# A change to a kernel

A Trainium2 kernel in raw Bass. Each change is traced through the code before it is run; then its result is given, and at the end why.

## The inputs

From the reference program:

~~~python
D_MODEL = 1024
BATCH = 1
SEQ = 256
DEPTH = 2
DEC_BATCH = 8
DEC_SEQ = 1
PAST_LEN = 2048
PAGE_SIZE = 128
N_HEADS = 4
HEAD_DIM = 64
GROUP_W = N_HEADS * HEAD_DIM
A_Q_LORA = 256
A_KV_LORA = 128
A_NOPE = 64
A_ROPE = 32
A_V = HEAD_DIM
ROPE_THETA = 10000.0
B_PATTERNS = ((128, 1), (512, 4), (2048, 16))
B_WIN_MAX = 2048
C_DK = HEAD_DIM
C_DV = HEAD_DIM
D_DK = 128
D_DV = HEAD_DIM
CHUNK = 64
Q_BLOCK = 128
D_FF = 2816
EPS = 1e-6
NEG_BIG = -1e30
MLA_SCALE = 1.0 / math.sqrt(A_NOPE + A_ROPE)
B_SCALE = 1.0 / math.sqrt(HEAD_DIM)
IN_WIDTHS = (A_Q_LORA, A_KV_LORA, A_ROPE,
             GROUP_W, GROUP_W, GROUP_W,
             N_HEADS * C_DK, N_HEADS * C_DK, N_HEADS * C_DV, N_HEADS, N_HEADS, N_HEADS * C_DV,
             N_HEADS * D_DK, N_HEADS * D_DK, N_HEADS * D_DV, N_HEADS * D_DV)
N_IN = sum(IN_WIDTHS)
kernel_name = 'hybrid_mla_dilated_mlstm_hgrn2_step'
~~~

The reference program's inputs, by name, type and shape:

~~~text
x_prompt: float32 [1, 256, 1024]
x_sample: float32 [8, 1, 1024]
cache_mla_latent: float32 [2, 160, 128, 128]
cache_mla_krope: float32 [2, 160, 128, 32]
cache_swa_k: float32 [2, 8, 2048, 4, 64]
cache_swa_v: float32 [2, 8, 2048, 4, 64]
state_mlstm_C: float32 [2, 8, 4, 64, 64]
state_mlstm_n: float32 [2, 8, 4, 64]
state_mlstm_m: float32 [2, 8, 4]
state_hgrn_S: float32 [2, 8, 4, 128, 64]
page_table: int32 [8, 16]
g_ffn1: float32 [2, 1024]
w1_gate: float32 [2, 1024, 2816]
w1_up: float32 [2, 1024, 2816]
w1_down: float32 [2, 2816, 1024]
g_mix: float32 [2, 1024]
w_in: float32 [2, 1024, 3752]
a_gq: float32 [2, 256]
a_wuq: float32 [2, 256, 384]
a_gqn: float32 [2, 64]
a_gqr: float32 [2, 32]
a_gkv: float32 [2, 128]
a_gkr: float32 [2, 32]
a_wukv: float32 [2, 128, 512]
a_gkn: float32 [2, 64]
b_gq: float32 [2, 64]
b_gk: float32 [2, 64]
c_bi: float32 [2, 4]
c_bf: float32 [2, 4]
c_gout: float32 [2, 256]
d_lb_logits: float32 [2, 512]
d_gout: float32 [2, 256]
w_out: float32 [2, 1024, 1024]
g_ffn2: float32 [2, 1024]
w2_gate: float32 [2, 1024, 2816]
w2_up: float32 [2, 1024, 2816]
w2_down: float32 [2, 2816, 1024]
~~~

## The kernel

This version passes the check below. Parts that the changes do not touch are left out, as marked.

~~~python
import concourse.bass as bass
from concourse import mybir
from contextlib import ExitStack
D_MODEL, SEQ, DEPTH, DEC, PAST, PAGE = 1024, 256, 2, 8, 2048, 128
H, HD, GW = 4, 64, 256
QL, KVL, NOPE, ROPE, DK = 256, 128, 64, 32, 128
D_FF, EPS = 2816, 1e-6
PATTERNS = ((128, 1), (512, 4), (2048, 16))
P = 128
NT = SEQ + DEC
KC = D_MODEL // P
FT = D_FF // P
BLK = 3
ROWS = (P, P, DEC)
QKW = NOPE + ROPE
PAGES = PAST // PAGE
NPAT = len(PATTERNS)
# ... lines 18 to 25 left out
SLABS = [(0, W_B, CQ), (BQ, 2 * GW, BQ), (BV, GW, BV), (MQ, 2 * GW, MQ), (MV, GW + 2 * H, MV),
# ... lines 27 to 32 left out
RING = 3
# ... lines 34 to 51 left out
K_SIN = K_COS + BLK * ROPE // 2
K_N = K_SIN + BLK * ROPE // 2
X_MQ, X_MK, X_MV, X_DI, X_CO, X_DG, X_QD, X_F, X_K, X_I, X_LF = 0, 64, 128, 192, 256, 320, 384, 512, 640, 768, 769
X_N = 770
A_SCALE, B_SCALE, M_SCALE, D_SCALE = (NOPE + ROPE) ** -0.5, HD ** -0.5, HD ** -0.5, DK ** -0.5
# ... lines 57 to 63 stand in the diff
N_SCRATCH = 11
CREDIT = 2
OUT_CREDIT = 3
RMAX = bass.bass_isa.ReduceOp.max
def tickets():
    out = []
    for n, (_, _, col) in enumerate(SLABS):
# ... lines 71 to 79 left out
def build(nc, t):
    f32 = mybir.dt.float32
    ACT, ALU, AX = mybir.ActivationFunctionType, mybir.AluOpType, mybir.AxisListType
    MUL, ADD, SUB, MAX, MIN = ALU.mult, ALU.add, ALU.subtract, ALU.max, ALU.min
    ctx = ExitStack()
    with ctx:
# ... lines 86 to 88 left out
        def sem(name):
            if name not in made:
                made[name] = ctx.enter_context(nc.semaphore(name))
            return made[name]
# ... lines 93 to 96 left out
        TM = sb("TM", [P, BLK, TMW])
# ... lines 98 to 116 left out
        sg = sb("sg", [P, 2, NT])
        st = sb("st", [P, 3 * 12])
        rs = sb("rs", [P, 3 * 12])
        rp = sb("rp", [P, 4, BLK * H * ROPE // 2])
# ... lines 121 to 135 left out
        sst = sb("sst", [P, 10])
        decs = sb("decs", [P, 5, (PAGES + 1) * H])
        SB = sb("SB", [P, DEC, NPAT, H])
        jq = sb("jq", [P, 2 * 16 + 3 * 32])
        nst = sb("nst", [P, 16])
        red = sb("red", [P, 2 * HD + 1])
# ... lines 142 to 144 left out
        U = sb("U", [P, 8968])
        def cut(buf, at, *shape):
            n = 1
            for d in shape:
                n *= d
            v = buf[:, at:at + n]
            if len(shape) == 1:
                return v
            names = "abcd"[:len(shape)]
            return v.rearrange("p (" + " ".join(names) + ") -> p " + " ".join(names), **dict(zip(names[1:], shape[1:])))
        actf = act_T[:, :, :].rearrange("p f t -> p (f t)")
# ... lines 156 to 160 left out
        S = cut(U, 4096, H, 3 * P)
# ... lines 162 to 185 left out
        SM = cut(U, 7168, 3, H, DK)
        sqo = cut(U, 3072, 2, 2 * H, HD)
        QD = cut(actf, 0, H, NT)
        FD = cut(actf, H * NT, H, NT)
        KD = cut(actf, 2 * H * NT, H, NT)
        E1 = cut(actf, 3 * H * NT, H, NT)
        D1 = cut(actf, 4 * H * NT, H, NT)
        E1g = cut(actf, 3 * H * NT, BLK, 2 * GW)
        E1v = cut(actf, 3 * H * NT, H, SEQ)
# ... lines 195 to 207 stand in the diff
        Qbc = cut(U, 6144, DEC, GW)
        SI = cut(U, 8192, X_N)
        KB = cut(hf, 0, K_SLOTS, NPAT, GW)
        qm = cut(hf, 0, DEC, GW)
        prod = cut(actf, 3072, NPAT, GW)
        dtmp = bsum[:, 0:2, :, :].rearrange("p a b h -> p a (b h)")
        lsum = mxs[:, 0, :]
        STC = cut(actf, 0, 16, HD)
        STD = cut(actf, 1024, 32, HD)
        OUTER = cut(actf, 3072, 32, HD)
        ps = [ctx.enter_context(nc.psum_tensor(f"bank{i}", [P, 512], f32)) for i in range(8)]
        def bank(i, rows, *shape):
            return cut(ps[i], 0, *shape)[0:rows]
        ident = cst[:, K_ID:K_ID + P]
        Lmask = cut(cst, K_LV, len(LEVELS) - 1, P)
# ... lines 223 to 236 stand in the diff
            eng.wait_ge(loaded[n % RING], (l * (LAYER_SLABS // RING) + more + (n // RING + 1)) * 32)
        def settled(eng):
            eng.sem_inc(sem("settled"), 1)
        block = ctx.enter_context(nc.Block())
        @block.sync
        def _(sp):
            sp.dma_start(pages[:, :], t["page_table"]).then_inc(sem("page_table_loaded"), 16)
            for b in range(2):
                sp.dma_start(xin[:, b, :], t["x_prompt"][0, b * P:(b + 1) * P, :]).then_inc(sem("x_loaded"), 16)
            sp.dma_start(xin[0:DEC, 2, :], t["x_sample"].rearrange("b s d -> (b s) d")).then_inc(sem("x_loaded"), 16)
            for dst, name in ((cst, "constants"), (gcols, "g_col"), (lbx, "lb_col"), (cbias, "c_bias")):
                sp.dma_start(dst[:], t[name]).then_inc(sem("constants_loaded"), 16)
            def ffn(l, f, n0):
                gate, up, down = (t[f"w{f + 1}_{x}"][bass.ds(l, 1)].rearrange("a (c p) n -> p (a c) n", p=P)
                                  for x in ("gate", "up", "down"))
                def gate_up(j, n):
                    dst = ring[:, n % RING, :].rearrange("p (g c n) -> p g c n", g=2, c=KC)
                    sp.dma_start(dst[:, 0], gate[:, :, bass.ds(j * (2 * P), 2 * P)]).then_inc(loaded[n % RING], 16)
                    sp.dma_start(dst[:, 1], up[:, :, bass.ds(j * (2 * P), 2 * P)]).then_inc(loaded[n % RING], 16)
                def down_tile(m, n):
                    dst = ring[:, n % RING, 0:FT * P].rearrange("p (c n) -> p c n", c=FT)
# ... lines 258 to 261 left out
                for j in range(RING):
                    if f == 0:
                        sp.wait_ge(sem("stream_out"), outs + j - 2)
                    else:
                        sp.wait_ge(sem("stream_out"), outs - KC + (OUT_SLABS[j][0] + OUT_SLABS[j][1]))
                    gate_up(j, n0 + j)
                with sp.Fori(1, NG // RING) as i:
                    for r in range(RING):
                        sp.wait_ge(sem("gate_up_out"), tiles + i * (2 * RING) + (2 * r + 2 - 2 * RING))
                        gate_up(i * RING + r, n0 + r)
                for j in range(NG // RING * RING, NG):
                    sp.wait_ge(sem("gate_up_out"), tiles + 2 * (j - RING + 1))
                    gate_up(j, n0 + j)
                for m in range(ND):
                    if m < RING:
                        sp.wait_ge(sem("gate_up_out"), tiles + 2 * (NG + m - RING + 1))
                    else:
                        sp.wait_ge(sem("stream_out"), outs + (m - RING + 1))
                    down_tile(m, n0 + NG + m)
            with sp.Fori(0, DEPTH) as l:
                ffn(l, 0, 0)
                w_in = t["w_in"][bass.ds(l, 1)].rearrange("a (c p) n -> p (a c) n", p=P)
                w_out = t["w_out"][bass.ds(l, 1)].rearrange("a (c p) n -> p (a c) n", p=P)
                def halves(src, c, w, n):
                    dst = ring[:, n % RING, 0:KC * w].rearrange("p (c n) -> p c n", c=KC)
                    for k in range(0, KC, KC // 2):
                        sp.dma_start(dst[:, k:k + KC // 2], src[:, k:k + KC // 2, c:c + w]).then_inc(loaded[n % RING], 16)
                def sample_pages(b, cache, dst, done):
                    src = t[cache][bass.ds(l, 1)].rearrange("a g p c -> p (a g) c")
                    settled(sp)
                    with sp.Fori(0, PAGES) as i:
                        page = sp.value_load(pages[0:1, bass.ds(i + b * PAGES, 1)], min_val=0, max_val=src.shape[1] - 1)
                        sp.dma_start(dst[:, bass.ds(i, 1), :], src[:, bass.ds(page, 1), :]).then_inc(done, 16)
                sp.wait_ge(sem("page_table_loaded"), 16)
                for i, (c, w, _) in enumerate(SLABS):
                    if i < RING:
                        sp.wait_ge(sem("stream_out"), l * (3 * KC) + (KC - RING + i + 1 + OUT_CREDIT))
                    else:
                        sp.wait_ge(sem("w_in_out"), l * NTK + ends[i - RING])
                    halves(w_in, c, w, FFN_SLABS + i)
# ... lines 302 to 331 stand in the diff
            sp.dma_start(t["y_sample"].rearrange("b s d -> (b s) d"), xin[0:DEC, 2, :]).then_inc(sem("y_stored"), 16)
            sp.wait_ge(sem("y_stored"), 32)
        @block.gpsimd
        def _(pool):
# ... lines 336 to 339 left out
            def shift(l, f):
                n = (PAST - 1) * GW
                for b in range(DEC // 2):
                    pool.wait_ge(sem("ffn_tiles"), l * (2 * FT) + (f * FT + 5 * b + 1 + CREDIT))
                    for x in ("k", "v"):
                        src = t[f"cache_swa_{x}"][bass.ds(l, 1)].rearrange("a b t w -> (a b) (t w)")
                        dst = t[f"s_swa_{x}"][bass.ds(l, 1)].rearrange("a b t w -> (a b) (t w)")
                        i = f * (DEC // 2) + b
# ... lines 348 to 353 stand in the diff
                pool.dma_start(wuq[:, :, :], t["a_wuq"][bass.ds(l, 1)].rearrange("a (c p) n -> p (a c) n", p=P))\
                    .then_inc(sem("small_loaded"), 16)
                pool.dma_start(wukv[:, :, :], t["a_wukv"][bass.ds(l, 1)].rearrange("a p (h n) -> p (a h) n", h=H))\
# ... lines 357 to 359 left out
                for name, c, w in (("mla_latent", CKV, KVL), ("mla_krope", CKR, ROPE), ("swa_k", BK, GW), ("swa_v", BV, GW)):
                    pool.dma_start(t["p_" + name][bass.ds(l, 1)].rearrange("a (b p) w -> p (a b) w", p=P),
                                   TM[:, 0:2, c:c + w]).then_inc(sem("rows_stored"), 16)
                    dst = t["s_" + name][bass.ds(l, 1)]
                    if name[0:3] == "mla":
                        dst = dst.rearrange("a b w -> (a b) w")
                    else:
                        dst = dst[:, :, PAST - 1:PAST, :].rearrange("a b t w -> (a b) (t w)")
                    pool.dma_start(dst, TM[0:DEC, 2, c:c + w]).then_inc(sem("rows_stored"), 16)
                pool.wait_ge(sem("mlstm_state"), l + 1)
                pool.dma_start(t["p_mlstm_C"][bass.ds(l, 1)].rearrange("a h k v -> k (a h) v"), CGS[0:HD, :, 0:HD])\
                    .then_inc(sem("prompt_states_stored"), 16)
                pool.dma_start(t["p_mlstm_n"][bass.ds(l, 1)].rearrange("a h k -> k (a h)").unsqueeze(2),
                               CGS[0:HD, :, HD:HD + 1], allow_slow_non_contiguous=True).then_inc(sem("prompt_states_stored"), 16)
                pool.dma_start(t["p_mlstm_m"][bass.ds(l, 1)].rearrange("a (h o) -> (a h) o", o=1),
                               CG[0:H, 7, SEQ - 1:SEQ]).then_inc(sem("prompt_states_stored"), 16)
                pool.wait_ge(sem("hgrn_state"), l + 1)
                pool.dma_start(t["p_hgrn_S"][bass.ds(l, 1)].rearrange("a h k v -> k (a h) v"), DGS)\
                    .then_inc(sem("prompt_states_stored"), 16)
                scr = t["scratch"][bass.ds(l, 1)].rearrange("a b h x -> (a b) h x")
                for g in range(4):
                    pool.dma_start(scr[:, :, g * HD:(g + 1) * HD],
                                   TM[0:DEC, 2, MQ + g * GW:MQ + (g + 1) * GW].rearrange("b (h d) -> b h d", h=H))\
                        .then_inc(sem("scratch_stored"), 16)
                for x, c in ((X_CO, GATE), (X_DG, GATE + GW)):
                    pool.dma_start(scr[:, :, x:x + HD], TM[0:DEC, 2, c:c + GW].rearrange("b (h d) -> b h d", h=H))\
                        .then_inc(sem("scratch_stored"), 16)
                for g in range(3):
                    pool.dma_start(scr[:, :, X_QD + g * DK:X_QD + (g + 1) * DK], SM[0:DEC, g])\
                        .then_inc(sem("scratch_stored"), 16)
                for g in range(2):
                    pool.dma_start(scr[:, :, X_I + g:X_I + g + 1], gTs[:, g, :].unsqueeze(2), allow_slow_non_contiguous=True)\
                        .then_inc(sem("scratch_stored"), 16)
                def rotary_keys(b):
                    kropes = t["cache_mla_krope"][bass.ds(l, 1)].rearrange("a g p c -> p (a g) c")
# ... lines 395 to 401 stand in the diff
                pool.wait_ge(sem("prompt_states_stored"), (l + 1) * 16 * N_PSTATE)
                for b in range(DEC):
                    if b + KR_SP < DEC:
                        rotary_keys(b + KR_SP)
# ... lines 406 to 424 stand in the diff
                    pool.dma_start(t["s_mlstm_C"][bass.ds(l, 1)].rearrange(
                        "a b h k v -> (a b h) k v")[:, 16 * j:16 * j + 16, :], STC[rows]).then_inc(sem("sample_states_stored"), 16)
                    pool.dma_start(t["s_mlstm_n"][bass.ds(l, 1)].rearrange(
                        "a b h k -> (a b h) k")[:, 16 * j:16 * j + 16], nst[rows]).then_inc(sem("sample_states_stored"), 16)
                    pool.dma_start(t["s_hgrn_S"][bass.ds(l, 1)].rearrange(
                        "a b h k v -> (a b h) k v")[:, 32 * j:32 * j + 32, :], STD[rows]).then_inc(sem("sample_states_stored"), 16)
                pool.dma_start(t["s_mlstm_m"][bass.ds(l, 1)].rearrange("a b (h o) -> (a b h) o", o=1),
                               sst[0:32, 3:4]).then_inc(sem("sample_states_stored"), 16)
                pool.wait_ge(sem("window_max"), l + 1)
                settled(pool)
                pool.partition_all_reduce(wmx[:, 2, :], wmx[:, 0, :], P, RMAX)\
                    .then_inc(sem("window_max_all"), 1)
                pool.wait_ge(sem("mixer_done"), l + 1)
# ... lines 438 to 440 left out
            pool.wait_ge(sem("prompt_states_stored"), DEPTH * N_PSTATE * 16)
            pool.wait_ge(sem("sample_states_stored"), DEPTH * N_SSTATE * 16)
        @block.scalar
        def _(act):
# ... lines 445 to 447 left out
            act.activation(lbs[:, :, 0:H], lbs[:, :, H:2 * H], ACT.Exp).then_inc(sem("lb_exp"), 1)
# ... lines 449 to 465 left out
            def copy_out(l, first, last):
                for k in range(first, last):
                    n, kind, i = TICKETS[k]
                    act.wait_ge(sem("w_in_out"), l * NTK + (k + 1))
                    if kind == "rows":
                        w = GW if n == 4 else SLABS[n][1]
                        dst, src = TM[0:ROWS[i], i, SLABS[n][2]:SLABS[n][2] + w], bank(k % 4, ROWS[i], w)
                    elif kind == "gate":
                        dst, src = sg[0:H, i, :], bank(k % 4, H, NT)
                    else:
                        dst, src = (QD if n == 6 else FD)[:, i, :], bank(k % 4, P, NT)
# ... lines 477 to 483 left out
            with act.Fori(0, DEPTH) as l:
# ... lines 485 to 521 left out
                for j in range(4):
                    rows = slice(32 * j, 32 * j + 32)
# ... lines 524 to 558 left out
                act.activation(D1[:, :, :], QD[:, :, :], ACT.Exp, scale=-1.0).then_inc(sem("dgates_exp"), 1)
                act.wait_ge(sem("forget_ready"), l + 1)
                act.activation(D1[:, :, :], FD[:, :, :], ACT.Ln).then_inc(sem("forget_log"), 1)
                for i, half in enumerate(LEVELS):
                    act.wait_ge(sem("level_diff"), l * len(LEVELS) + (i + 1))
                    if half > 1:
                        dv, ev = (v.rearrange("p h (n r s) -> p (h n) r s", r=2, s=half) for v in (D1v, E1v))
                        act.activation(ev[:, :, 0, :], dv[:, :, 0, :], ACT.Exp, scale=-1.0)
                        act.activation(ev[:, :, 1, :], dv[:, :, 1, :], ACT.Exp).then_inc(sem("level_exp"), 1)
                    else:
                        act.activation(E1v, D1v, ACT.Exp)
                        act.activation(E2[:, :, :], D1v, ACT.Exp, scale=-1.0).then_inc(sem("level_exp"), 1)
# ... lines 571 to 579 left out
                last.then_inc(sem("end_copied"), 1)
                act.wait_ge(sem("squares3"), l + 1)
                inverse_roots(rs, st, [(0, 16, HD)]).then_inc(sem("roots3"), 1)
                for i in range(4):
                    act.wait_ge(sem("mixed_out"), l * 4 + (i + 1))
                    act.copy(o_T[:, 4 + i, 0:SEQ], bank(4 + i, P, SEQ)).then_inc(sem("mixed_turned"), 1)
                def copy_pages(b, c):
                    act.wait_ge(sem("lat_turned"), (l * DEC + b) * 4 + (c + 1))
                    act.copy(latT[:, 4 * c:4 * c + 4, :], bank(c % 2, P, 4, P)).then_inc(sem("lat_copied"), 1)
                copy_pages(0, 0)
                for b in range(DEC):
                    for c in range(4):
# ... lines 592 to 595 left out
                        if c == 2:
                            act.wait_ge(sem("kr_turned"), l * DEC + (b + 1))
                            act.copy(krT, bank(2, P, 4 * P)).then_inc(sem("kr_copied"), 1)
                        for g in range(4 * c, 4 * c + 4):
                            n = (l * DEC + b) * PAGES + g
                            act.wait_ge(sem("page_out"), n + 1)
                            act.activation(SQ[:, g % 4, :], bank(4 + g % 4, P, GW), ACT.Square).then_inc(sem("page_squared"), 1)
                    act.wait_ge(sem("page_taken"), (l * DEC + b + 1) * PAGES)
# ... lines 604 to 609 stand in the diff
                last.then_inc(sem("oA_copied"), 1)
                for i in range(4):
                    act.wait_ge(sem("q_spread"), l * 4 + (i + 1))
                    last = act.copy(Qbc[:, 2 * i:2 * i + 2, :], bank(i, P, 2, GW))
                last.then_inc(sem("q_spread_copied"), 1)
# ... lines 615 to 622 stand in the diff
                for g in range(2):
                    for h in range(H):
                        src = cut(ps[4 + g], 0, DEC, H)[0:HD, :, h]
                        last = act.copy(o_T[HD * (h % 2):HD * (h % 2) + HD, 4 + 2 * g + h // 2, SEQ:NT], src)
                last.then_inc(sem("states_copied"), 1)
                act.wait_ge(sem("window_shifted_max"), l + 1)
                act.activation(SB[:, :, :, :], SB[:, :, :, :], ACT.Exp, scale=B_SCALE)
                act.activation(wmx[:, 3, :], wmx[:, 3, :], ACT.Exp, scale=B_SCALE).then_inc(sem("window_exp"), 1)
                act.wait_ge(sem("rows_stored"), (l + 1) * 16 * N_STORE)
                act.wait_ge(sem("scratch_stored"), (l + 1) * 16 * N_SCRATCH)
                norm(l, 2)
                ffn(l, 1)
            for b in range(BLK):
                for g in range(2):
                    i = 2 * b + g
# ... lines 638 to 640 left out
        def _(dve):
            dve.memset(sqx[:, :], 0.0).then_inc(sem("ffn_tiles"), CREDIT)
            dve.memset(ssum[:, :], 0.0).then_inc(sem("stream_added"), CREDIT)
            dve.memset(sst[:, :], 0.0).then_inc(sem("stream_out"), OUT_CREDIT)
# ... lines 645 to 647 left out
            dve.tensor_tensor(lbs[:, :, H:2 * H], lbx[:, :, :], rep(lbt[:, 0, :], 1, DEPTH), SUB).then_inc(sem("lb_shifted"), 1)
# ... lines 649 to 673 left out
                                             MUL, MUL).then_inc(sem("h_ready"), 1)
# ... lines 675 to 791 left out
                    .then_inc(sem("qk_final"), 1)
# ... lines 793 to 820 left out
                dve.tensor_tensor(CG[r, 7, T], CG[r, 5, T], CG[r, 3, T], ADD).then_inc(sem("mgates_ready"), 1)
# ... lines 822 to 939 left out
                dve.tensor_tensor(ctxT[:, :, SEQ + b], t1, t0, MUL).then_inc(sem("ctx_done"), 1)
            def latent_samples(l):
                for b in range(DEC):
                    for g in range(PAGES):
                        n = (l * DEC + b) * PAGES + g
                        dve.wait_ge(sem("page_squared"), n + 1)
# ... lines 946 to 961 left out
                    dve.tensor_tensor(lmx[:, 2, :], lmx[:, 1, :], new, MAX)
                    dve.drain()
                    dve.tensor_tensor(SA[:, K:], new, lmx[:, 2, :], SUB)
                    sv = SA[:, 0:K].rearrange("p (g h) -> p g h", h=H)
                    dve.tensor_tensor(sv, sv, rep(lmx[:, 2, :], 1, PAGES), SUB).then_inc(sem("latent_shifted"), 1)
# ... lines 967 to 972 stand in the diff
                dve.tensor_tensor(qm[s], rep(TM[s, 2, BQ:BQ + GW], 1, DEC), rep(ident[s, 0:DEC], 2, GW), MUL)
                dve.tensor_tensor(prod[s, 0, :], TM[s, 2, BQ:BQ + GW], TM[s, 2, BK:BK + GW], MUL)
                dve.drain()
                dve.tensor_reduce(nst1[:, 1, :], prod[s, 0, :].rearrange("p (h d) -> p h d", h=H), AX.X, ADD)
                dve.drain()
# ... lines 978 to 1021 stand in the diff
                dve.tensor_copy(HS[:, 1, :], ps[5][r, HD + 1:2 * HD + 1])
                dve.drain()
                dve.scalar_tensor_tensor(sst[r, 4:5], sst[r, 4:5], -1.0, sst[r, 4:5], MUL, MAX)
                dve.drain()
                dve.tensor_tensor(sst[r, 4:5], sst[r, 4:5], sst[r, 9:10], MAX)
                dve.drain()
                dve.reciprocal(sst[r, 4:5], sst[r, 4:5])
# ... lines 1029 to 1040 left out
            def windows(l):
                dve.wait_ge(sem("q_spread_copied"), l + 1)
                settled(dve)
                for b in range(DEC):
                    slot = b % K_SLOTS
                    dve.drain()
                    dve.wait_ge(k_loaded[slot], (l * (DEC // K_SLOTS) + (b // K_SLOTS + 1)) * 16 * NPAT)
# ... lines 1048 to 1109 left out
        def _(pe):
            def turn(out, src, rows):
                return pe.transpose(out, src, ident[0:rows, 0:rows])
# ... lines 1113 to 1123 left out
                pe.wait_ge(sem("h_ready"), l * (3 * KC) + (2 * f + 1) * KC)
# ... lines 1125 to 1193 left out
                pe.wait_ge(sem("qk_final"), l + 1)
# ... lines 1195 to 1248 left out
                pe.wait_ge(sem("mgates_ready"), l + 1)
# ... lines 1250 to 1319 left out
            def values(l, b):
                pe.wait_ge(sem("latent_summed"), l * DEC + (b + 1))
                if b:
                    pe.wait_ge(sem("ctx_done"), l * DEC + b)
                for g in range(PAGES):
                    pe.matmul(ps[3][:, 128:132], lat(b)[:, g, :], PA[:, g * H:(g + 1) * H],
                              start=(g == 0), stop=(g == PAGES - 1))
                pe.matmul(ps[3][:, 132:136], ones[:, 0:P], lsum[:, :], start=True, stop=True).then_inc(sem("ctx_out"), 1)
            def latent_samples(l):
# ... lines 1329 to 1335 stand in the diff
                        pe.wait_ge(sem("lat_copied"), l * (DEC * 4) + (c - 1))
                    for g in range(4):
                        last = turn(bank(c % 2, P, 4, P)[:, g, :], lat(b)[:, 4 * c + g, :], P)
                    last.then_inc(sem("lat_turned"), 1)
                def rotary_scores(b):
                    pe.wait_ge(sem("kr_copied"), l * DEC + (b + 1))
                    if b:
                        pe.wait_ge(sem("ctx_done"), l * DEC + b)
                    for j in range(4):
                        last = pe.matmul(cut(ps[3], 16 * j, 4, H), krT[:, j * P:(j + 1) * P], qrb[:, b], start=True, stop=True)
                    last.then_inc(sem("kr_scores"), 1)
                turn_pages(0, 0)
                for b in range(DEC):
                    for c in range(4):
                        if c < 3:
                            turn_pages(b, c + 1)
# ... lines 1352 to 1360 stand in the diff
                            n = (l * DEC + b) * PAGES + g
                            if b or g >= 4:
                                pe.wait_ge(sem("page_taken"), n - 3)
                            pe.matmul(bank(4 + g % 4, P, GW + DEC * H), latT[:, g, :], wuk[:, :], start=True, stop=True)\
                                .then_inc(sem("page_out"), 1)
# ... lines 1366 to 1370 left out
                pe.wait_ge(sem("ctx_done"), (l + 1) * DEC)
# ... lines 1372 to 1375 left out
            def samples(l):
                s = slice(0, DEC)
# ... lines 1378 to 1381 left out
                pe.matmul(bank(6, P, DEC, H), ones[s, 0:P], nsm[:, 1], start=True, stop=True)
                for g in range(2):
# ... lines 1384 to 1390 stand in the diff
                settled(pe)
                for g in range(2):
                    last = turn(bank(4 + g, HD, 32), HS[:, g, :], 32)
# ... lines 1394 to 1396 left out
                pe.wait_ge(sem("window_v_loaded"), (l + 1) * DEC * NPAT * 16)
# ... lines 1398 to 1404 left out
            def w_out(l):
                pe.wait_ge(sem("states_copied"), l + 1)
                pe.wait_ge(sem("mixer_done"), l + 1)
                for i, (m0, k) in enumerate(OUT_SLABS):
# ... lines 1409 to 1411 left out
                    for m in range(m0, m0 + k):
                        pe.wait_ge(sem("stream_added"), l * (3 * KC) + (KC + m + 1))
# ... lines 1414 to 1421 left out
                pe.wait_ge(sem("h_ready"), l * (3 * KC) + 2 * KC)
# ... lines 1423 to 1481 left out
def kernel(**x):
# ... lines 1483 to 1511 left out
    t["scratch"] = nc.dram_tensor("scratch", (DEPTH, DEC, H, X_N), f32, kind="Internal").ap()
# ... lines 1513 to 1525 left out
~~~

## The check

Each version is built for the chip and then run in the instruction-level simulator with its race detector on. The run must end, and the outputs must be finite and agree with the reference within bounds. A version can fail by a data race, a semaphore race, a deadlock, NaN or inf, wrong values, a read of memory that it has not written, or a refusal by the build. The simulator fills memory that was never written with NaN and refuses most reads of bytes that still belong to an earlier tile. The race detector takes semaphore waits and drains, with what follows from them, as order. Queue order serves between TensorE's matmuls and transposes, except in the row-tile case below; on another engine it does not order a compute instruction's write after an earlier compute instruction's read, whatever the distance. It also counts as data races, when nothing orders them, two engines on one PSUM bank and 32-partition quadrant, reads included; two matmuls from different row tiles of one tiling mode into one bank and quadrant; and two Pool instructions in which different Q7 cores both read or both write the same 16 partitions, the cores being counted from each operand's start partition. A wait on an engine's compute instruction covers its earlier compute instructions. Most reads of SBUF or PSUM bytes last written under another tensor's name are refused, padding included.

## Change 1, to the kernel above

~~~diff
--- before.py
+++ after.py
@@ -57,7 +57,8 @@
 X_MIN = -43.0
 RING_LAT = 2 * RING
 K_SLOTS = 2
-KR_SP = 4
+KR_EARLY = 3
+KR_SP = 6
 N_STORE = 8
 N_PSTATE = 4
 N_SSTATE = 3 * 4 + 1
@@ -195,13 +196,13 @@
         D1v = cut(actf, 4 * H * NT, H, SEQ)
         CG = cut(hf, 0, KC, NT)
         latU = cut(U, 0, DEC - RING_LAT, PAGES, KVL)
-        kr = cut(U, 4096, DEC, PAGES * ROPE)
-        krT = cut(actf, 5120, 4 * P)
+        krU = cut(U, 4096, DEC - KR_EARLY, PAGES * ROPE)
+        krT = cut(U, 7680, 4 * P)
         def lat(b):
             if b >= RING_LAT:
                 return latU[:, b - RING_LAT]
             return cut(ring[:, (FFN_SLABS + len(SLABS) + b // 2) % RING, :], (b % 2) * PAGES * KVL, PAGES, KVL)
-        SQ = cut(actf, 4096, 4, GW)
+        SQ = cut(U, 6656, 4, GW)
         latT = cut(hf, 0, PAGES, P)
         num, rsk, SA, PA, ssq = (decs[:, i, :] for i in range(5))
         VB = cut(U, 0, DEC, NPAT, GW)
@@ -223,14 +224,18 @@
         selh = cut(cst, K_SELH, H, P)
         cos = cut(cst, K_COS, BLK, ROPE // 2)
         sin = cut(cst, K_SIN, BLK, ROPE // 2)
+        def kr(b):
+            if b >= KR_EARLY:
+                return krU[:, b - KR_EARLY]
+            return (cut(actf, FT * NT - PAGES * ROPE, PAGES * ROPE), rp[:, :, :].rearrange("p a n -> p (a n)")[:, 0:PAGES * ROPE],
+                    sg[:, :, :].rearrange("p a n -> p (a n)")[:, 0:PAGES * ROPE])[b]
         def rotary(b):
-            return kr[:, b, :].rearrange("p (g c) -> p g c", g=PAGES)
+            return kr(b).rearrange("p (g c) -> p g c", g=PAGES)
         def rep(ap, at, n):
             shape = list(ap.shape)
             return ap.unsqueeze(at).broadcast_to(shape[:at] + [n] + shape[at:])
         loaded = [sem(f"slot_loaded_{i}") for i in range(RING)]
-        lat_loaded = [sem(f"latent_loaded_{b}") for b in range(DEC)]
-        kr_loaded = [sem(f"rotary_keys_loaded_{b}") for b in range(DEC)]
+        pages_loaded = [sem(f"pages_loaded_{b}") for b in range(DEC)]
         k_loaded = [sem(f"window_k_loaded_{i}") for i in range(K_SLOTS)]
         ends = [max(i for i, k in enumerate(TICKETS) if k[0] == n) + 1 for n in range(len(SLABS))]
         def slab_arrived(eng, l, n, more=0):
@@ -302,30 +307,46 @@
                 for b in range(RING_LAT):
                     if b % 2 == 0:
                         sp.wait_ge(sem("w_in_out"), l * NTK + ends[len(SLABS) - RING + b // 2])
-                    sample_pages(b, "cache_mla_latent", lat(b), lat_loaded[b])
+                    sample_pages(b, "cache_mla_latent", lat(b), pages_loaded[b])
+                sp.wait_ge(sem("h_ready"), l * (3 * KC) + 2 * KC)
+                sp.wait_ge(sem("qk_final"), l + 1)
+                sp.wait_ge(sem("mgates_ready"), l + 1)
+                for b in range(KR_EARLY):
+                    sample_pages(b, "cache_mla_krope", rotary(b), pages_loaded[b])
                 sp.wait_ge(sem("mixed_turned"), (l + 1) * 4)
                 sp.wait_ge(sem("scratch_stored"), (l + 1) * 16 * N_SCRATCH)
                 sp.wait_ge(sem("prompt_states_stored"), (l + 1) * 16 * N_PSTATE)
-                for b in range(KR_SP):
-                    sample_pages(b, "cache_mla_krope", rotary(b), kr_loaded[b])
+                scr = t["scratch"][bass.ds(l, 1)].rearrange("a b h x -> (a b) h x")
+                for b in range(KR_EARLY, KR_SP):
+                    sample_pages(b, "cache_mla_krope", rotary(b), pages_loaded[b])
+                    if b > KR_EARLY:
+                        continue
+                    for j in range(4):
+                        rows = slice(32 * j, 32 * j + 32)
+                        for dst, src in ((SI[rows, :], scr.rearrange("b h x -> (b h) x")),
+                                         (STC[rows], t["state_mlstm_C"][bass.ds(l, 1)].rearrange(
+                                             "a b h k v -> (a b h) k v")[:, 16 * j:16 * j + 16, :]),
+                                         (nst[rows], t["state_mlstm_n"][bass.ds(l, 1)].rearrange(
+                                             "a b h k -> (a b h) k")[:, 16 * j:16 * j + 16]),
+                                         (sst[rows, 0:1], t["state_mlstm_m"][bass.ds(l, 1)].rearrange(
+                                             "a b (h o) -> (a b h) o", o=1)),
+                                         (STD[rows], t["state_hgrn_S"][bass.ds(l, 1)].rearrange(
+                                             "a b h k v -> (a b h) k v")[:, 32 * j:32 * j + 32, :])):
+                            sp.dma_start(dst, src).then_inc(sem("state_loaded"), 16)
                 for b in range(RING_LAT, DEC):
-                    sample_pages(b, "cache_mla_latent", lat(b), lat_loaded[b])
+                    sample_pages(b, "cache_mla_latent", lat(b), pages_loaded[b])
                 for i, (m, k) in enumerate(OUT_SLABS):
                     sp.wait_ge(sem("ctx_out"), l * DEC + (2 * i + 2))
                     halves(w_out, m * P, k * P, FFN_SLABS + len(SLABS) + i)
-                def window(x, b, dst, done):
-                    src = t[f"cache_swa_{x}"][bass.ds(l, 1)].rearrange("a b t w -> (a b) t w")
-                    for i, (w, d) in enumerate(PATTERNS):
-                        sp.dma_start(dst[:, i, :], src[b, PAST - w:PAST - w + (w // d - 1) * d + 1:d, :]).then_inc(done, 16)
-                sp.wait_ge(sem("ctx_done"), (l + 1) * DEC)
-                for b in range(DEC):
-                    window("v", b, VB[:, b], sem("window_v_loaded"))
+                cache = t["cache_swa_k"][bass.ds(l, 1)].rearrange("a b t w -> (a b) t w")
                 for b in range(DEC):
                     if b == 0:
                         sp.wait_ge(sem("q_spread"), (l + 1) * 4)
                     if b >= K_SLOTS:
                         sp.wait_ge(sem("window_products"), l * DEC + (b - K_SLOTS + 1))
-                    window("k", b, KB[:, b % K_SLOTS], k_loaded[b % K_SLOTS])
+                    for i, (w, d) in enumerate(PATTERNS):
+                        sp.dma_start(KB[:, b % K_SLOTS, i, :], cache[b, PAST - w:PAST - w + (w // d - 1) * d + 1:d, :])\
+                            .then_inc(k_loaded[b % K_SLOTS], 16)
                 ffn(l, 1, FFN_SLABS + MIX_SLABS)
             sp.wait_ge(sem("y_turned"), 6)
             sp.dma_start(t["y_prompt"][0].rearrange("(b p) d -> p b d", p=P), xin[:, 0:2, :]).then_inc(sem("y_stored"), 16)
@@ -348,6 +369,37 @@
                         pool.dma_start(dst[i:i + 1, 0:n].rearrange("a (q n) -> (a q) n", q=64),
                                        src[i:i + 1, GW:GW + n].rearrange("a (q n) -> (a q) n", q=64))\
                             .then_inc(sem("window_shifted"), 16)
+            qd, fd, kd = (jq[:, 32 + 32 * g:64 + 32 * g] for g in range(3))
+            q, k = jq[:, 0:16], jq[:, 16:32]
+            def state_d(l):
+                pool.wait_ge(sem("state_loaded"), (l + 1) * 16 * 20)
+                for j in range(4):
+                    r = slice(32 * j, 32 * j + 32)
+                    pool.tensor_copy(jq[r, 0:32].rearrange("p (g k) -> p g k", g=2),
+                                     SI[r, 0:2 * HD].rearrange("p (g k) -> p g k", g=2)[:, :, 16 * j:16 * j + 16])
+                    pool.tensor_copy(jq[r, 32:128].rearrange("p (g k) -> p g k", g=3),
+                                     SI[r, X_QD:X_I].rearrange("p (g k) -> p g k", g=3)[:, :, 32 * j:32 * j + 32])
+                pool.tensor_tensor(OUTER, rep(kd, 2, HD), rep(SI[:, X_DI:X_DI + HD], 1, 32), MUL)
+                pool.tensor_tensor(STD, STD, rep(fd, 2, HD), MUL)
+                pool.drain()
+                pool.tensor_tensor(STD, STD, OUTER, ADD)
+                pool.drain()
+                pool.tensor_tensor(OUTER, STD, rep(qd, 2, HD), MUL).then_inc(sem("state_d_products"), 1)
+            def state_c(l):
+                pool.wait_ge(sem("state_exp"), l + 1)
+                pool.tensor_scalar(k, k, sst[:, 8:9], M_SCALE, MUL, MUL)
+                pool.tensor_scalar(cut(actf, 0, 1024), cut(actf, 0, 1024), sst[:, 7:8], None, MUL)
+                pool.tensor_scalar(nst[:, :], nst[:, :], sst[:, 7:8], None, MUL)
+                pool.drain()
+                pool.wait_ge(sem("state_d_summed"), l + 1)
+                O16 = OUTER[:, 0:16, :]
+                pool.tensor_tensor(O16, rep(k, 2, HD), rep(SI[:, X_MV:X_MV + HD], 1, 16), MUL)
+                pool.tensor_tensor(nst[:, :], nst[:, :], k, ADD)
+                pool.drain()
+                pool.tensor_tensor(STC, STC, O16, ADD)
+                pool.tensor_tensor(k, nst[:, :], q, MUL)
+                pool.drain()
+                pool.tensor_tensor(O16, STC, rep(q, 2, HD), MUL).then_inc(sem("states_updated"), 1)
             with pool.Fori(0, DEPTH) as l:
                 pool.dma_start(gains[:, :], t["gains"][bass.ds(l, 1)].rearrange("a n -> (a n)").partition_broadcast(P))\
                     .then_inc(sem("small_loaded"), 16)
@@ -395,7 +447,7 @@
                     settled(pool)
                     with pool.Fori(0, PAGES) as i:
                         page = pool.value_load(pages[0:1, bass.ds(i + b * PAGES, 1)], min_val=0, max_val=kropes.shape[1] - 1)
-                        pool.dma_start(rotary(b)[:, bass.ds(i, 1), :], kropes[:, bass.ds(page, 1), :]).then_inc(kr_loaded[b], 16)
+                        pool.dma_start(rotary(b)[:, bass.ds(i, 1), :], kropes[:, bass.ds(page, 1), :]).then_inc(pages_loaded[b], 16)
                 pool.wait_ge(sem("page_table_loaded"), 16)
                 pool.wait_ge(sem("mixed_turned"), (l + 1) * 4)
                 pool.wait_ge(sem("scratch_stored"), (l + 1) * 16 * N_SCRATCH)
@@ -406,19 +458,16 @@
                     pool.wait_ge(sem("latent_max"), l * DEC + b + 1)
                     settled(pool)
                     pool.partition_all_reduce(lmx[:, 1, :], lmx[:, 0, :], P, RMAX).then_inc(sem("latent_max_all"), 1)
+                    if b == 2:
+                        state_d(l)
+                    if b == 4:
+                        state_c(l)
                 pool.wait_ge(sem("ctx_done"), (l + 1) * DEC)
-                pool.wait_ge(sem("scratch_stored"), (l + 1) * 16 * N_SCRATCH)
-                for j in range(4):
-                    rows = slice(32 * j, 32 * j + 32)
-                    pool.dma_start(SI[rows, :], scr.rearrange("b h x -> (b h) x")).then_inc(sem("state_loaded"), 16)
-                    pool.dma_start(STC[rows], t["state_mlstm_C"][bass.ds(l, 1)].rearrange(
-                        "a b h k v -> (a b h) k v")[:, 16 * j:16 * j + 16, :]).then_inc(sem("state_loaded"), 16)
-                    pool.dma_start(nst[rows], t["state_mlstm_n"][bass.ds(l, 1)].rearrange(
-                        "a b h k -> (a b h) k")[:, 16 * j:16 * j + 16]).then_inc(sem("state_loaded"), 16)
-                    pool.dma_start(sst[rows, 0:1], t["state_mlstm_m"][bass.ds(l, 1)].rearrange(
-                        "a b (h o) -> (a b h) o", o=1)).then_inc(sem("state_loaded"), 16)
-                    pool.dma_start(STD[rows], t["state_hgrn_S"][bass.ds(l, 1)].rearrange(
-                        "a b h k v -> (a b h) k v")[:, 32 * j:32 * j + 32, :]).then_inc(sem("state_loaded"), 16)
+                cache = t["cache_swa_v"][bass.ds(l, 1)].rearrange("a b t w -> (a b) t w")
+                for b in range(DEC):
+                    for i, (w, d) in enumerate(PATTERNS):
+                        pool.dma_start(VB[:, b, i, :], cache[b, PAST - w:PAST - w + (w // d - 1) * d + 1:d, :])\
+                            .then_inc(sem("window_v_loaded"), 16)
                 pool.wait_ge(sem("states_updated"), l + 1)
                 for j in range(4):
                     rows = slice(32 * j, 32 * j + 32)
@@ -604,6 +653,9 @@
                     inverse_roots(rsk, ssq, [(0, PAGES * H, NOPE)]).then_inc(sem("page_roots"), 1)
                     act.wait_ge(sem("latent_shifted"), l * DEC + (b + 1))
                     act.activation(PA, SA, ACT.Exp, scale=A_SCALE).then_inc(sem("latent_exp"), 1)
+                    if b == 3:
+                        act.wait_ge(sem("state_m"), l + 1)
+                        act.activation(sst[:, 7:10], sst[:, 4:7], ACT.Exp).then_inc(sem("state_exp"), 1)
                 act.wait_ge(sem("oA_out"), l + 1)
                 for i in range(2):
                     last = act.copy(o_T[:, i, :], bank(4 + i, P, NT))
@@ -615,8 +667,6 @@
                 act.wait_ge(sem("vnew_turned"), l + 1)
                 act.copy(wmx[:, 1, :], bank(6, P, DEC * H))
                 act.copy(vT[:, :, :], bank(7, P, 2, DEC)).then_inc(sem("vnew_copied"), 1)
-                act.wait_ge(sem("state_m"), l + 1)
-                act.activation(sst[:, 7:10], sst[:, 4:7], ACT.Exp).then_inc(sem("state_exp"), 1)
                 act.wait_ge(sem("squares4"), l + 1)
                 inverse_roots(rs[0:32], st[0:32], [(0, 2, HD)]).then_inc(sem("roots4"), 1)
                 act.wait_ge(sem("states_turned"), l + 1)
@@ -967,6 +1017,19 @@
                     dve.wait_ge(sem("latent_exp"), l * DEC + (b + 1))
                     dve.tensor_reduce(lsum[:, :], PA[:, 0:K].rearrange("p (g h) -> p h g", h=H), AX.X, ADD)\
                         .then_inc(sem("latent_summed"), 1)
+                    if b == 2:
+                        dve.wait_ge(sem("state_loaded"), (l + 1) * 16 * 20)
+                        dve.tensor_tensor(sst[:, 2:3], sst[:, 0:1], SI[:, X_LF:X_LF + 1], ADD)
+                        dve.drain()
+                        dve.tensor_tensor(sst[:, 3:4], sst[:, 2:3], SI[:, X_I:X_I + 1], MAX)
+                        dve.drain()
+                        dve.tensor_tensor(sst[:, 4:5], sst[:, 2:3], sst[:, 3:4], SUB)
+                        dve.tensor_tensor(sst[:, 5:6], SI[:, X_I:X_I + 1], sst[:, 3:4], SUB)
+                        dve.tensor_scalar(sst[:, 6:7], sst[:, 3:4], -1.0, None, MUL).then_inc(sem("state_m"), 1)
+                    if b == 4:
+                        dve.wait_ge(sem("state_d_products"), l + 1)
+                        dve.tensor_reduce(red[:, HD + 1:], OUTER.rearrange("p k v -> p v k"), AX.X, ADD)\
+                            .then_inc(sem("state_d_summed"), 1)
                 context(l, DEC - 1)
             def spread(l):
                 s = slice(0, DEC)
@@ -978,44 +1041,10 @@
                 dve.tensor_tensor(nsm[:, 1], rep(nst1[:, 1, :], 1, DEC), rep(ident[s, 0:DEC], 2, H), MUL)\
                     .then_inc(sem("q_masked"), 1)
             def states(l):
-                dve.wait_ge(sem("state_loaded"), (l + 1) * 16 * 20)
-                for j in range(4):
-                    r = slice(32 * j, 32 * j + 32)
-                    dve.tensor_copy(jq[r, 0:32].rearrange("p (g k) -> p g k", g=2),
-                                    SI[r, 0:2 * HD].rearrange("p (g k) -> p g k", g=2)[:, :, 16 * j:16 * j + 16])
-                    dve.tensor_copy(jq[r, 32:128].rearrange("p (g k) -> p g k", g=3),
-                                    SI[r, X_QD:X_I].rearrange("p (g k) -> p g k", g=3)[:, :, 32 * j:32 * j + 32])
-                dve.tensor_tensor(sst[:, 2:3], sst[:, 0:1], SI[:, X_LF:X_LF + 1], ADD)
-                dve.drain()
-                dve.tensor_tensor(sst[:, 3:4], sst[:, 2:3], SI[:, X_I:X_I + 1], MAX)
-                dve.drain()
-                dve.tensor_tensor(sst[:, 4:5], sst[:, 2:3], sst[:, 3:4], SUB)
-                dve.tensor_tensor(sst[:, 5:6], SI[:, X_I:X_I + 1], sst[:, 3:4], SUB)
-                dve.tensor_scalar(sst[:, 6:7], sst[:, 3:4], -1.0, None, MUL).then_inc(sem("state_m"), 1)
-                qd, fd, kd = (jq[:, 32 + 32 * g:64 + 32 * g] for g in range(3))
-                dve.tensor_tensor(OUTER, rep(kd, 2, HD), rep(SI[:, X_DI:X_DI + HD], 1, 32), MUL)
-                dve.tensor_tensor(STD, STD, rep(fd, 2, HD), MUL)
-                dve.drain()
-                dve.tensor_tensor(STD, STD, OUTER, ADD)
-                dve.drain()
-                dve.tensor_tensor(OUTER, STD, rep(qd, 2, HD), MUL)
-                dve.drain()
-                dve.tensor_reduce(red[:, HD + 1:], OUTER.rearrange("p k v -> p v k"), AX.X, ADD)
-                dve.wait_ge(sem("state_exp"), l + 1)
                 q, k = jq[:, 0:16], jq[:, 16:32]
-                dve.tensor_scalar(k, k, sst[:, 8:9], M_SCALE, MUL, MUL)
-                dve.drain()
-                O16 = OUTER[:, 0:16, :]
-                dve.tensor_tensor(O16, rep(k, 2, HD), rep(SI[:, X_MV:X_MV + HD], 1, 16), MUL)
-                dve.drain()
-                dve.scalar_tensor_tensor(cut(actf, 0, 1024), cut(actf, 0, 1024), sst[:, 7:8], cut(actf, 3072, 1024), MUL, ADD)
-                dve.scalar_tensor_tensor(nst[:, :], nst[:, :], sst[:, 7:8], k, MUL, ADD)
-                dve.drain()
-                dve.tensor_tensor(O16, STC, rep(q, 2, HD), MUL)
-                dve.tensor_tensor(k, nst[:, :], q, MUL)
-                dve.drain()
-                dve.tensor_reduce(red[:, 0:HD], O16.rearrange("p k v -> p v k"), AX.X, ADD)
-                dve.tensor_reduce(red[:, HD:HD + 1], k, AX.X, ADD).then_inc(sem("states_updated"), 1)
+                dve.wait_ge(sem("states_updated"), l + 1)
+                dve.tensor_reduce(red[:, 0:HD], OUTER[:, 0:16, :].rearrange("p k v -> p v k"), AX.X, ADD)
+                dve.tensor_reduce(red[:, HD:HD + 1], k, AX.X, ADD).then_inc(sem("states_summed"), 1)
                 dve.wait_ge(sem("red_out"), l + 1)
                 r = slice(0, 32)
                 dve.tensor_copy(sst[r, 4:5], ps[5][r, HD:HD + 1])
@@ -1329,7 +1358,7 @@
                 pe.wait_ge(sem("mixed_turned"), (l + 1) * 4)
                 def turn_pages(b, c):
                     if c == 0:
-                        pe.wait_ge(lat_loaded[b], (l + 1) * (PAGES * 16))
+                        pe.wait_ge(pages_loaded[b], (l + 1) * (2 * PAGES * 16))
                     if b:
                         pe.wait_ge(sem("lat_copied"), (l * DEC + b) * 4 + (c - 1))
                     elif c >= 2:
@@ -1352,9 +1381,8 @@
                         elif b + 1 < DEC:
                             turn_pages(b + 1, 0)
                         if c == 2:
-                            pe.wait_ge(kr_loaded[b], (l + 1) * (PAGES * 16))
                             for j in range(4):
-                                last = turn(bank(2, P, 4, P)[:, j, :], kr[:, b, j * P:(j + 1) * P], P)
+                                last = turn(bank(2, P, 4, P)[:, j, :], kr(b)[:, j * P:(j + 1) * P], P)
                             last.then_inc(sem("kr_turned"), 1)
                         pe.wait_ge(sem("lat_copied"), (l * DEC + b) * 4 + (c + 1))
                         for g in range(4 * c, 4 * c + 4):
@@ -1384,7 +1412,7 @@
                     last = turn(bank(7, P, 2, DEC)[:, g, :], TM[s, 2, BV + g * P:BV + (g + 1) * P], DEC)
                 last.then_inc(sem("vnew_turned"), 1)
                 pe.wait_ge(sem("oA_copied"), l + 1)
-                pe.wait_ge(sem("states_updated"), l + 1)
+                pe.wait_ge(sem("states_summed"), l + 1)
                 pe.matmul(bank(5, 32, 2 * HD + 1), cst[:, K_SELJ:K_SELJ + 32], red[:, :], start=True, stop=True)\
                     .then_inc(sem("red_out"), 1)
                 pe.wait_ge(sem("heads_ready"), l + 1)
~~~

### Trace

1. Hunks in order.
- Constants: `KR_SP` 4 to 6, `KR_EARLY = 3` added.
- Buffers: `kr` becomes `krU` (U 4096, five batches); `krT` moves from `actf` 5120 to U 7680; `SQ` moves from `actf` 4096 to U 6656.
- `kr(b)`: batches 0 to 2 live in the tail of `actf`, in `rp` and in `sg`. `lat_loaded` and `kr_loaded` merge into `pages_loaded`.
- SP: early rotary loads behind three waits; state loads moved here from Pool; window V loads move to Pool.
- Pool: new `state_d` and `state_c`, called in the batch loop at b = 2 and b = 4; the rotary increment is renamed; the state loads are removed.
- ACT: `state_exp` moves to b = 3.
- DVE: `state_m` at b = 2, `state_d_summed` at b = 4; `states` shrinks.
- PE: waits on `pages_loaded` and `states_summed`.

2. Space and early buffers. `krU` holds 5 x 512 = 2560 elements, U 4096..6656. `SQ` takes 6656..7680, `krT` 7680..8192, and `SI` 8192..8962, inside the 8968 of U. `actf` has 22 x 264 = 5808 elements, so `kr(0)` is 5296..5808, past `D1` (4224..5280) and `OUTER` (3072..5120). `rp` holds 4 x 3 x 4 x 16 = 768 and `sg` 2 x 264 = 528, both at least 512. The sizes fit. The SP waits on `h_ready`, `qk_final` and `mgates_ready` precede the three early loads.

3. Merged semaphore. Each `pages_loaded[b]` receives 16 latent pages and 16 rotary pages, each adding 16: 512 per layer. PE waits `(l + 1) * (2 * PAGES * 16)`, which is 512, then 1024. Only the full count is awaited. Rotary sources: SP 0 to 5, Pool 6 and 7 (b + 6 < 8 for b = 0 and 1). Each batch is loaded exactly once.

4. Could the new cross-engine waits form a cycle? At b = 2 Pool signals `latent_max_all`, then waits `state_loaded`, supplied by SP with 4 x 5 = 20 DMAs, matching `16 * 20`. DVE at b = 2 makes `state_m`; ACT at b = 3 makes `state_exp`. Pool's `state_d_products` follows its b = 2 reduction; DVE consumes it at b = 4 and gives `state_d_summed`. Pool's `state_c` comes after its b = 4 reduction, which DVE needs to get that far. Every producer precedes its consumer, so there is no cycle.

5. `state_d`, operation by operation. After `state_loaded`, the loop over j runs
`pool.tensor_copy(jq[r, 0:32]...` and `pool.tensor_copy(jq[r, 32:128]...`
for r = 0:32, 32:64, 64:96, 96:128. The very next instruction is
`pool.tensor_tensor(OUTER, rep(kd, 2, HD), rep(SI[:, X_DI:X_DI + HD], 1, 32), MUL)`.
Here `kd` is `jq[:, 96:128]`, the columns the second copy of each j has just written. Is there a drain or a wait between them? The printed lines hold none; the first `pool.drain()` comes after the `STD` multiply, which itself reads `fd` = `jq[:, 64:96]`.

6. Did the removed DVE form have something here? Yes: between the copies and its `OUTER` product stood the `sst` chain, with two `dve.drain()` calls. That chain went to DVE at b = 2, and its drains went with it. On Pool nothing took their place.

7. Can Pool program order serve instead? The Trainium skill's GPSIMD page says consecutive Pool instructions are not a barrier between Q7 cores, and that reading partitions a different core wrote in the preceding instruction can give stale bytes. With cores counted from the operand's start partition, the j = 1 copy has its first core write partitions 32..47, while the full 128-partition product reads those partitions with the third core. So `jq` is written and read by different cores with no order. The same pair also reads `SI[32:64]` with different cores, which the check counts as well. This pair is met in every schedule, in layer 0.

8. Second place: `SQ` and `krT` in U against `SM`. `SM = cut(U, 7168, 3, H, DK)` covers 7168..8704. Pool stores it by
`pool.dma_start(scr[:, :, X_QD + g * DK:...], SM[0:DEC, g])`, adding to `scratch_stored`. `SQ[:, 2]` and `SQ[:, 3]` are U 7168..7680 and `krT` is 7680..8192, all on top of `SM`. Does the first ACT write wait for those DMAs? For b = 0, ACT waits `page_out`; PE waits `mixed_turned` and `pages_loaded[0]`. SP issues latent 0 and rotary 0 before its `scratch_stored` wait, so `pages_loaded[0]` no longer implies the stores. ACT's printed `scratch_stored` wait comes near the end of the layer. Pool's wait precedes its b = 0 reduction, but that reduction follows the batch 0 squares. The printed lines order nothing; some ACT and DVE lines are left out, so this is a strong second finding.

9. Remaining places. `state_c` uses `k`, `STC` and `nst`, each step drained before its dependent read; `OUTER` is reused only after `state_d_summed`. DVE's `spread` writes `prod` (`actf` 3072..3328) over `OUTER`: DVE has by then consumed `latent_max_all` for b = 5, which Pool signals after `state_c`, so that overlap is ordered. `red[:, HD + 1:]` is 64 wide, equal to HD. PE's `red` read waits `states_summed`, a DVE increment that covers the earlier sum. No Pool operand is in PSUM.

10. Weighing. The missing order between the `jq` copies and the `kd` product is certain on every schedule and fully printed; the `SM` overlap is a further unordered access of the same kind and comes even earlier, in batch 0. Both are data races. Wrong values could follow, but the race detector should report first. The forecast is a failure by data race.

Verdict before the run: it fails with a data race (chance of passing: 4 in 100).

### Result

The version failed with a data race.

~~~text
RaceCondition: Single-core race (core 0)
WRITE(U) without proper synchronization with prior op READ(U) that updates scratch_stored to 112, but this WRITE only waited on scratch_stored >= 0. The prior op is SDMA packets on SWDGE queue 0 (qPoolDynamic) engines 0,1,2,3,4,5,6,7 (#29 on engine 0).
Prior Instruction I-2192 :  PL DMACopy out=[dt.float32@scratch_set:R[Pool_tmp_2190][[770, 32], [1, 1], [1, 128]], R64[Pool_bcreg1_lo:Pool_bcreg1_hi]] in=[dt.float32@U_set+7168:[[8968, 8], [128, 4], [1, 128]], R64[Pool_bcreg1_lo:Pool_bcreg1_hi]] queue=qPoolDynamic mode=Copy oob_is_err=True cce_op=AluOpType.bypass single_packet=False ant_dge_precooked=False  update:S[scratch_stored]+=16
Current Instruction I-3420 : ACT Activation wait:S[page_out]>=R[Activation_tmp_3417] out=[dt.float32@U_set+7168:[[8968, 128], [1, 256]]] in=[dt.float32@bank6_set:[[512, 128], [1, 256]], 0, 1, 0] func=ActivationFunctionType.Square  update:S[page_squared]++1
~~~

## Trying a fix

Step 8 found it: I-2192, the seventh scratch store (112), reads `SM` at U 7168 while I-3420 squares bank6 into `SQ[:, 2]` there. ACT needs both store waits. Also mended: step 5's missing Pool drains, and `prod`, which overwrites `OUTER` before `states` sums it.

~~~diff
--- before.py
+++ after.py
@@ -211,5 +211,5 @@
         KB = cut(hf, 0, K_SLOTS, NPAT, GW)
         qm = cut(hf, 0, DEC, GW)
-        prod = cut(actf, 3072, NPAT, GW)
+        prod = cut(rp[:, :, :].rearrange("p a n -> p (a n)"), 0, NPAT, GW)
         dtmp = bsum[:, 0:2, :, :].rearrange("p a b h -> p a (b h)")
         lsum = mxs[:, 0, :]
@@ -374,4 +374,5 @@
             def state_d(l):
                 pool.wait_ge(sem("state_loaded"), (l + 1) * 16 * 20)
+                pool.drain()
                 for j in range(4):
                     r = slice(32 * j, 32 * j + 32)
@@ -380,4 +381,5 @@
                     pool.tensor_copy(jq[r, 32:128].rearrange("p (g k) -> p g k", g=3),
                                      SI[r, X_QD:X_I].rearrange("p (g k) -> p g k", g=3)[:, :, 32 * j:32 * j + 32])
+                pool.drain()
                 pool.tensor_tensor(OUTER, rep(kd, 2, HD), rep(SI[:, X_DI:X_DI + HD], 1, 32), MUL)
                 pool.tensor_tensor(STD, STD, rep(fd, 2, HD), MUL)
@@ -637,4 +639,6 @@
                     act.copy(latT[:, 4 * c:4 * c + 4, :], bank(c % 2, P, 4, P)).then_inc(sem("lat_copied"), 1)
                 copy_pages(0, 0)
+                act.wait_ge(sem("scratch_stored"), (l + 1) * 16 * N_SCRATCH)
+                act.wait_ge(sem("prompt_states_stored"), (l + 1) * 16 * N_PSTATE)
                 for b in range(DEC):
                     for c in range(4):
~~~

ACT now writes `SQ` and `krT` only after the stores that SP also awaits; those stores do not need the latent batches, so no cycle arises. The drains order the `jq` copies on both sides. `prod` takes 768 elements, exactly `rp`, whose batch 1 keys are consumed before `ctx_done` completes; `O16` then survives `spread`. The risk is a left-out line that uses `rp` late, or another overlap of the moved buffers. Chance of passing: 73 in 100.

The patched version failed with a semaphore race.

~~~text
SemaphoreRace: SP (I-1269) increments semaphore 109:pages_loaded_6 from 256 to 272 and is not ordered after Pool (I-2349)'s wait for it >= 256, which can be met by Pool (I-2278) (incremented it to 16), Pool (I-2278) (incremented it to 32), Pool (I-2278) (incremented it to 48), Pool (I-2278) (incremented it to 64), Pool (I-2278) (incremented it to 80), Pool (I-2278) (incremented it to 96), Pool (I-2278) (incremented it to 112), Pool (I-2278) (incremented it to 128), Pool (I-2278) (incremented it to 144), Pool (I-2278) (incremented it to 160), Pool (I-2278) (incremented it to 176), Pool (I-2278) (incremented it to 192), Pool (I-2278) (incremented it to 208), Pool (I-2278) (incremented it to 224), Pool (I-2278) (incremented it to 240), Pool (I-2278) (incremented it to 256) and also by Pool (I-2278) (incremented it to 32), Pool (I-2278) (incremented it to 48), Pool (I-2278) (incremented it to 64), Pool (I-2278) (incremented it to 80), Pool (I-2278) (incremented it to 96), Pool (I-2278) (incremented it to 112), Pool (I-2278) (incremented it to 128), Pool (I-2278) (incremented it to 144), 
~~~

### A second try, on top of the first

The first fault no longer shows; the run now stops at a semaphore race that it hid. Pool I-2349 waits for `pages_loaded_6` at 256, the count of Pool's own sixteen rotary increments by I-2278. SP I-1269 adds sixteen latent pages to the same semaphore, unordered with that wait, so a mixture can also meet 256. The message is cut after its second list. No printed `wait_ge` writes that wait. Change 1 set it off by merging the two semaphores, and step 3 looked only at PE's full count. Batches 6 and 7 are the only ones fed by both engines. Pool's rotary loads there need a semaphore of their own, which PE awaits too; batches 0 to 5, all SP's, stay merged.

~~~diff
--- before.py
+++ after.py
@@ -237,4 +237,5 @@
         loaded = [sem(f"slot_loaded_{i}") for i in range(RING)]
         pages_loaded = [sem(f"pages_loaded_{b}") for b in range(DEC)]
+        kr_loaded = {b: sem(f"rotary_keys_loaded_{b}") for b in range(KR_SP, DEC)}
         k_loaded = [sem(f"window_k_loaded_{i}") for i in range(K_SLOTS)]
         ends = [max(i for i, k in enumerate(TICKETS) if k[0] == n) + 1 for n in range(len(SLABS))]
@@ -450,5 +451,5 @@
                     with pool.Fori(0, PAGES) as i:
                         page = pool.value_load(pages[0:1, bass.ds(i + b * PAGES, 1)], min_val=0, max_val=kropes.shape[1] - 1)
-                        pool.dma_start(rotary(b)[:, bass.ds(i, 1), :], kropes[:, bass.ds(page, 1), :]).then_inc(pages_loaded[b], 16)
+                        pool.dma_start(rotary(b)[:, bass.ds(i, 1), :], kropes[:, bass.ds(page, 1), :]).then_inc(kr_loaded[b], 16)
                 pool.wait_ge(sem("page_table_loaded"), 16)
                 pool.wait_ge(sem("mixed_turned"), (l + 1) * 4)
@@ -1363,5 +1364,7 @@
                 def turn_pages(b, c):
                     if c == 0:
-                        pe.wait_ge(pages_loaded[b], (l + 1) * (2 * PAGES * 16))
+                        pe.wait_ge(pages_loaded[b], (l + 1) * ((2 if b < KR_SP else 1) * PAGES * 16))
+                        if b >= KR_SP:
+                            pe.wait_ge(kr_loaded[b], (l + 1) * (PAGES * 16))
                     if b:
                         pe.wait_ge(sem("lat_copied"), (l * DEC + b) * 4 + (c - 1))
~~~

Now `pages_loaded[6]` and `pages_loaded[7]` count SP's 256 per layer, and the two new semaphores count Pool's 256, so a Pool wait at 256 has one source only. PE waits for both before batch 6 or 7; Pool issues those loads in its first two batches, so no cycle arises. Two more semaphores still leave fewer than the original sixteen here. The remaining risk is a left-out use of `rp`, or an overlap that no run has reached yet. Chance of passing: 75 in 100.

The patched version passed the check.

The runs confirm that the first race goes with the ACT waits and the second with the split semaphores; nothing was run on a chip. The patch cures both, giving up the batch 0 squares' overlap with the stores and part of the merge.

The drains and the `prod` move are untested alone. "ACT needs both store waits" says more than is shown: the first message calls for the `scratch_stored` wait, and nothing printed shows that the `prompt_states_stored` wait is needed too. The second message breaks off inside its second list, not after it; the printed part of that list names only Pool's increments, so SP's share in the mixture is inferred from the missing order that the message reports. "`prod`, which overwrites `OUTER` before `states` sums it" rests on the left-out call order. ACT's late `scratch_stored` wait is now redundant and could go.

## Why change 1 failed

The rule for the first fault is the checker's: an unordered read and write of the same bytes is a race. Before the change `SQ` lay at `actf` 4096, away from `SM`, and the SP loads into U followed the store waits.

For a wait for at least a count, an increment that it did not count makes no semaphore race with that wait when ordered after the wait or after the counted increments. SP's latent increments for batch 6 were ordered after neither. Before the change, separate latent and rotary semaphores kept the two engines' counts apart.

On a chip the square can overwrite `SM` before the store reads it, so `SI` may get wrong values. The Trainium skill's DMA page makes the completion semaphore the available order. Harm is timing-dependent and not run.

The trace in hindsight. Step 8 decided the first fault, with the right addresses. Step 10 ranked it behind the `jq` finding while noting that it is met earlier.

Step 3's "Only the full count is awaited" is false: the second run shows a Pool wait at half the first layer's count.

The `jq` race of steps 5 to 7 was not reported, since the first message came earlier; the patched version has drains on both sides of the copies. Step 4's no-cycle claim held where tested: the patched version ran to the end.

Step 9 rests on left-out lines for DVE's `latent_max_all` wait. It also stops short: order alone does not keep the `OUTER` values that `prod` at `actf` 3072..3328 overwrites, if `spread` comes before `states`, as is likely. The patched version moved `prod`; no run showed wrong values without that.

To carry over. When a scratch buffer moves onto memory that an outgoing DMA still reads, trace the first write back to that DMA's completion semaphore. When two semaphores merge, check each wait on the result, partial counts included, against every engine that increments it.
